# A change to a kernel

A Trainium2 kernel in raw Bass. Each change is traced through the code before it is run; then its result is given, and at the end why.

## The inputs

From the reference program:

~~~python
D_MODEL = 1024
BATCH = 1
SEQ = 512
DEPTH = 1
N_META = 16
BLOCK_Q = 128
A_HEADS = 8
A_HEAD_DIM = 64
A_WIDTH = A_HEADS * A_HEAD_DIM
IDX_HEADS = 8
IDX_DIM = 64
TOPK_MAX = 256
B_HEADS = 8
B_NOPE = 64
B_ROPE = 32
B_V = 64
B_WIDTH = B_HEADS * B_V
Q_LORA = 256
KV_LORA = 128
ROPE_THETA = 10000.0
REL_BUCKETS = 32
REL_MAX_DIST = 128
D_MIX = A_WIDTH + B_WIDTH
IN_SPLITS = (
    A_WIDTH,
    A_WIDTH,
    A_WIDTH,
    A_WIDTH,
    IDX_HEADS * IDX_DIM,
    IDX_DIM,
    IDX_HEADS,
    Q_LORA,
    KV_LORA,
    B_ROPE,
    B_WIDTH,
)
D_IN = sum(IN_SPLITS)
IN_OFFSETS = tuple(int(v) for v in np.cumsum(IN_SPLITS)[:-1])
ALPHA = (2.0 * DEPTH) ** 0.25
BETA = (8.0 * DEPTH) ** -0.25
LN_EPS = 1e-5
RMS_EPS = 1e-6
NEG = float(np.finfo(np.float32).min)
kernel_name = "hymba_dsa_mla_deepnorm"
_drawn_inputs = setup_inputs
def setup_inputs(seed: int = 0) -> dict:
    key = jax.random.key(seed)
    ks = jax.random.split(key, 16)
    f32 = jnp.float32
    nrm = lambda k, shape: jax.random.normal(k, shape, dtype=f32)
    return {
        "x": nrm(ks[0], (BATCH, SEQ, D_MODEL)),
        "meta_tokens": nrm(ks[1], (N_META, D_MODEL)),
        "ln_emb_g": 1.0 + 0.02 * nrm(ks[2], (D_MODEL,)),
        "ln_emb_b": 0.02 * nrm(ks[3], (D_MODEL,)),
        "w_in": nrm(ks[4], (DEPTH, D_MODEL, D_IN)) * D_MODEL ** -0.5,
        "w_uq": nrm(ks[5], (DEPTH, Q_LORA, B_HEADS * (B_NOPE + B_ROPE))) * Q_LORA ** -0.5,
        "q_norm_g": 1.0 + 0.02 * nrm(ks[6], (DEPTH, Q_LORA)),
        "w_ukv": nrm(ks[7], (DEPTH, KV_LORA, B_HEADS * (B_NOPE + B_V))) * KV_LORA ** -0.5,
        "kv_norm_g": 1.0 + 0.02 * nrm(ks[8], (DEPTH, KV_LORA)),
        "rel_bias": 0.2 * nrm(ks[9], (REL_BUCKETS, A_HEADS)),
        "w_out": nrm(ks[10], (DEPTH, D_MIX, D_MODEL)) * (D_MIX ** -0.5) * BETA,
        "ln_post_g": 1.0 + 0.02 * nrm(ks[11], (DEPTH, D_MODEL)),
        "ln_post_b": 0.02 * nrm(ks[12], (DEPTH, D_MODEL)),
    }
def setup_inputs(seed=0):
    import zlib
    import numpy as np
    out = dict(_drawn_inputs(seed))
    spreads = {}
    factors = {'ln_emb_g': 2.732,
     'ln_emb_b': 2.824,
     'q_norm_g': 8.0,
     'kv_norm_g': 8.0,
     'rel_bias': 8.0,
     'ln_post_g': 2.829,
     'ln_post_b': 2.887}
    for name, (base, spread) in spreads.items():
        noise = np.random.default_rng([zlib.crc32(name.encode()), seed]).standard_normal(out[name].shape)
        drawn = base * np.exp(spread * noise) if base else spread * noise
        out[name] = __import__('jax').numpy.asarray(drawn.astype(out[name].dtype))
    for name, factor in factors.items():
        out[name] = (out[name] * factor).astype(out[name].dtype)
    return out
~~~

## The kernel

This version passes the check below. Parts that the changes do not touch are left out, as marked.

~~~python
import math
from contextlib import ExitStack
import concourse.bass as bass
import concourse.mybir as mybir
import numpy as np
F32 = mybir.dt.float32
F32R = mybir.dt.float32r
BF16 = mybir.dt.bfloat16
ALU = mybir.AluOpType
ACT = mybir.ActivationFunctionType
AX_X = mybir.AxisListType.X
P = 128
D = 1024
DC = D // P
META = 16
NQ = 512
T = META + NQ
QT = NQ // P
TILES = [(4, META), (0, P), (1, P), (2, P), (3, P)]
HEADS = 8
HD = 64
PAIRS = HEADS // 2
ROPE = 32
QL = 256
KVL = 128
TOPK = 128
PICKED = TOPK - META
ROUNDS = PICKED // 8
SWAP = [*range(16, 32), *range(16)]
BUCKETS = 32
ALPHA = 2.0 ** 0.25
LN_EPS = 1e-5
RMS_EPS = 1e-6
SCALE_A = HD ** -0.5
SCALE_B = (HD + ROPE) ** -0.5
SCALE_W = HEADS ** -0.5
MASKED = float(2.0 ** 100)
FUTURE = -1e38
TAKEN = -3.4e38
QA, KA, VA, GA, QI, KI, WI, CQ, CKV, KPE, GB = 0, 512, 1024, 1536, 2048, 2560, 2624, 2632, 2888, 3016, 3048
CHUNKS = [(128 * j, min(128, T - 128 * j)) for j in range(5)]
NK = [META + 128 * (i + 1) for i in range(QT)]
POFF = [0, 144, 416, 816]
PW = 1344
SOFF = [800, 0, 1024, 272]
UNITS = [[3, 1, 0], [2]]
CO = [0, 512, 912, 1184, 1328]
IOFF = [896, 1024, 512, 0]
IW = 1280
VECW = 656
RING = 4
RAW = 3
BLOCKS = [("cq", 0), ("cq", 1), ("ckv", 0), ("kk", 0), ("qi", 0), ("qi", 1), ("gate", 0), ("gate", 1), ("qi", 2),
# ... lines 54 to 58 left out
EXTRA = [("out", 4), ("out", 5)]
NB = {b: n for n, b in enumerate(BLOCKS)}
UPQ = [(("uv", 0), 4), (("uqk", 2), 0), (("uqk", 2), 2), (("uqk", 2), 4)]
UPK = [(("uv", 0), 6), (("uv", 0), 7), (("uqk", 2), 6), (("uqk", 2), 7)]
SLOT, PREV = [], []
# ... lines 64 to 73 left out
LOW_BY_DVE = [b in (("out", 0), ("out", 2), ("out", 4)) for b in BLOCKS]
HIGH_BY_DVE = [b in (("cq", 0), ("cq", 1)) for b in BLOCKS]
def last_reader(b):
    kind, n = BLOCKS[b]
    return {"ckv": ("ckv", 0, 1), "kk": ("kk", 0, 1),
            "uqpe": ("qpe", 1, 0), "uv": ("kn", 1, 1), "uqk": ("kn", 3, 1), "va": ("va", n // 2, 4),
            "ka": ("ka", n, 1), "out": ("out", n, 3)}.get(kind, (kind, n, 0))
def schedule():
    order, loaded = [], [0]
    def need(block, extra=0):
        while loaded[0] < len(BLOCKS) and (loaded[0] <= NB[block] or extra):
            prev = PREV[loaded[0]]
            if (prev is not None and ("J",) + last_reader(prev) not in order
                    or BLOCKS[loaded[0]] in EXTRA and ("S", 2 * HEADS - 1) not in order):
                assert loaded[0] > NB[block], (block, BLOCKS[prev])
                break
            extra -= loaded[0] > NB[block]
            order.append(("W", loaded[0]))
            loaded[0] += 1
    def job(kind, n=0, m=0, extra=1):
        block = {"cq": ("cq", 1), "ckv": ("ckv", 0), "kk": ("kk", 0), "qpe": ("uqpe", 0), "uv": ("uv", 0),
                 "qn": UPQ[n % PAIRS][0], "kn": UPK[n % PAIRS][0], "va": ("va", 2 * n + 1)}.get(kind, (kind, n))
        need(block)
        order.append(("J", kind, n, m))
        need(block, extra)
# ... lines 99 to 118 left out
    def pick(count):
        for _ in range(min(count, len(halves))):
            order.append(("TOPK", *halves.pop(0)))
# ... lines 122 to 155 left out
    for g in range(2 * HEADS):
# ... lines 157 to 162 left out
            if g == HEADS - 1:
                jobs = [("qa", 0), ("ka", 0, 0), ("ka", 0, 1)]
        elif more:
            jobs = [("ka", p + 1, 0), ("ka", p + 1, 1)] if g % 2 else [("qa", p + 1)]
        else:
            jobs = [("out", *outs.pop(0)) for _ in range(6 if g % 2 == 0 else 4)]
        pair = (g - 3) // 2 if g >= 3 and g % 2 else None
        late = pair is not None and g >= HEADS - 1 and more or g == HEADS - 1
        order.append(("S", g))
        if g > HEADS and g % 2 and more:
            job(*jobs.pop(0), extra=0)
        order.append(("X", g))
        if g < HEADS:
            pick(1)
        if jobs[0][0] == "qn":
            order.append(("QPE", jobs[0][1]))
            job(*jobs.pop(0), extra=0)
            order[-2:] = order[:-3:-1]
        if pair is not None and not late:
            order += [("PV", pair, 0), ("PV", pair, 1)]
        if g >= HEADS and not more:
            for _ in range(3 if g % 2 == 0 else 2):
                job(*jobs.pop(0))
        order.append(("R", g))
        if HEADS <= g < 2 * HEADS - 2:
            order.append(("FOLD", g - HEADS + 2))
        if g < HEADS and g % 2 == 0:
            pick(1 if g == 0 else 2)
        if g == HEADS - 1:
            assert not halves
            order += [("MASK",), ("BIAS",), ("FOLD", 0), ("FOLD", 1)]
        for n, j in enumerate(jobs):
            if late and n == len(jobs) - 1:
                order.append(("PV", pair, 0))
# ... lines 197 to 220 left out
        job("out", 6, t)
        if t == QT - 1:
            order.append(("LNQ",))
        job("out", 7, t)
        order += [("LNB", t), ("LNC", t)]
    return order
ORDER = schedule()
JOBS = [s[1:] for s in ORDER if s[0] == "J"]
NJ = {j: n for n, j in enumerate(JOBS)}
EMPTY = {"cq": (1, 0), "ckv": (1, 0), "kk": (4, 2), "qi": (1, 1), "gate": (1, 0), "qpe": (0, 2), "uv": (1, 0),
         "qn": (1, 1), "kn": (1, 1), "va": (1, 0), "qa": (2, 2), "ka": (4, 4), "out": (0, 1), "tq": (2, 0)}
BY_ACT, BY_DVE = [0], [0]
for _j in JOBS:
    BY_ACT.append(BY_ACT[-1] + EMPTY[_j[0]][0])
    BY_DVE.append(BY_DVE[-1] + EMPTY[_j[0]][1])
BLOCK_OF = {"cq": lambda n, m: [("cq", 0), ("cq", 1)], "ckv": lambda n, m: [("ckv", 0)],
            "kk": lambda n, m: [("kk", 0)], "qpe": lambda n, m: [("uqpe", 0)], "uv": lambda n, m: [("uv", 0)],
            "qn": lambda n, m: [UPQ[n][0]], "kn": lambda n, m: [UPK[n][0]],
            "va": lambda n, m: [("va", 2 * n), ("va", 2 * n + 1)]}
MIXED = [s[1] for s in ORDER if s[0] == "MIX"]
LAST_JOB = [NJ[last_reader(_b)] for _b in range(len(BLOCKS))]
LAST_IN_JOB = max(n for n, j in enumerate(JOBS) if j[0] not in ("out", "tq"))
TOPK_HALF = [(3,), (0, 1, 2)]
def build(nc, x, meta, ln_emb_g, ln_emb_b, rel_bias, ln_post_g, ln_post_b, weights, gains, onehot, cos_t,
          sin_t, out):
    vec_dram = nc.dram_tensor("bias_vector", (HEADS, VECW), F32, kind="Internal").ap()
    bias_dram = nc.dram_tensor("bias_by_distance", (HEADS, P, VECW), F32, kind="Internal").ap()
    ctx = ExitStack()
    with ctx:
        def sb(name, shape, dt=F32, into=None):
            return (into or ctx).enter_context(nc.sbuf_tensor(name, shape, dt))
        def sem(name):
            return ctx.enter_context(nc.semaphore(name))
        res = sb("res", [P, QT, D])
# ... lines 255 to 278 left out
        mv = sb("mv", [P, 5, 2])
        rstd = sb("rstd", [P, 5])
# ... lines 281 to 319 left out
        post_g, post_b = pr[:, 0, 0:D], pr[:, 1, 0:D]
        oh_sb = iw[0:BUCKETS, 0:VECW]
        vec_sb = mix[0:HEADS, 0:2, :].rearrange("p a n -> p (a n)")[:, 0:VECW]
        ps_s = ctx.enter_context(nc.psum_tensor("ps_s", [P, 1536], F32))
        ps_t = ctx.enter_context(nc.psum_tensor("ps_t", [P, 1024], F32))
        ps_o = ctx.enter_context(nc.psum_tensor("ps_o", [P, 512], F32))
        ps_j = ctx.enter_context(nc.psum_tensor("ps_j", [P, 2, 512], F32))
# ... lines 327 to 336 left out
        post_in = sem("post_in")
# ... lines 338 to 346 left out
        stats = sem("stats")
        root = sem("root")
        xn_done = sem("xn_done")
# ... lines 350 to 354 left out
        shift = sem("shift")
        ln_pool = sem("ln_pool")
        y_pool = sem("y_pool")
# ... lines 358 to 361 left out
        job_mm = sem("job_mm")
        job_act = sem("job_act")
        job_dve = sem("job_dve")
# ... lines 365 to 383 left out
        t_act = sem("t_act")
        t_dve = sem("t_dve")
        o_mm = sem("o_mm")
        o_mix = sem("o_mix")
        mix_h = sem("mix_h")
        mix_l = sem("mix_l")
        ln_s = sem("ln_s")
        y_done = sem("y_done")
        bn_s = sem("bn_s")
        eps = sem("eps")
        kp = sem("kp")
        squared = sem("squared")
        rope_m = sem("rope_m")
        def hbank(c):
            return (ps_s[:, 512:1024], ps_o[:, :], ps_t[:, 512:1024], ps_s[:, 1024:1536])[c % 4]
        def ibank(h, u):
            w = (512, 512, 256)[u]
            if h % 2 == 0:
                return ps_s[:, 512 * u:512 * u + w]
            return ps_o[:, 0:w] if u == 2 else ps_t[:, 512 * u:512 * u + w]
        def vec_bank(n):
            return (ps_s[0:HEADS, 0:512], ps_t[0:HEADS, P:P + VECW - 512])[n]
        def mixed(low_, c):
            if c < 4:
                return (hl if low_ else hh)[:, c, 0:NQ]
            return (mbl if low_ else mbh)[:, c - 4, :]
        def cells(buf, b):
            kind = BLOCKS[b][0]
            rows = 4 if kind == "uqpe" else DC
            cols = {"kk": HD + ROPE + HEADS}.get(kind, P)
            return buf[:, 0:rows, 0:cols]
        def raw_of(b):
            return cells(raw[:, b % RAW, :, :], b)
        def ring_of(high, b):
            buf, slot = (wh if high else wl), SLOT[b]
            if slot >= RING:
                buf, slot = (wxh if high else wxl), slot - RING
            return cells(buf[:, :, slot * P:slot * P + P], b)
        def low_made(eng, b):
            eng.wait_ge(w_low, max(LOW_BY_DVE[:b + 1].count(False), 2))
            if any(LOW_BY_DVE[:b + 1]):
                eng.wait_ge(w_low_dve, LOW_BY_DVE[:b + 1].count(True))
        def slot_free(eng, b):
            if PREV[b] is not None:
                eng.wait_ge(job_mm, LAST_JOB[PREV[b]] + 1)
            if SLOT[b] >= RING:
                eng.wait_ge(s_min, 8 * HEADS)
        def high_made(eng, b):
            if HIGH_BY_DVE[b]:
                eng.wait_ge(w_high_dve, HIGH_BY_DVE[:b + 1].count(True))
            else:
                eng.wait_ge(w_high, HIGH_BY_DVE[:b + 1].count(False))
        def low_part(eng, b, done):
            high_made(eng, b)
            slot_free(eng, b)
            eng.tensor_tensor(ring_of(False, b), raw_of(b), ring_of(True, b).bitcast(F32),
                              ALU.subtract).then_inc(done, 1)
        def high_part(act, b):
            act.wait_ge(raw_in[b % RAW], 16 * (b // RAW + 1))
            slot_free(act, b)
            act.activation(ring_of(True, b), raw_of(b), ACT.Copy).then_inc(w_high, 1)
        def q_free(act, kind, n):
            if kind == "qi" and n >= 2:
                act.wait_ge(i_mm, 3 * (n - 1))
            if kind == "qa":
                act.wait_ge(i_mm, 3 * PAIRS)
                if n >= 2:
                    act.wait_ge(s_mm, 2 * (HEADS + 2 * n - 2))
        def k_free(act, n):
            if n:
                act.wait_ge(s_mm, 2 * (HEADS + 2 * n))
            else:
                act.wait_ge(s_mm, 2 * HEADS)
                act.wait_ge(job_mm, NJ["kn", PAIRS - 1, 1] + 1)
                act.wait_ge(rope_t, 2)
                act.wait_ge(low_dve, 3)
                act.wait_ge(kp, 5)
                act.wait_ge(qpe_in, 32 * PAIRS)
# ... lines 462 to 492 left out
        def _(pool):
# ... lines 494 to 507 left out
            for stage, *arg in ORDER:
                if stage == "W":
                    if arg[0] == 0:
                        pool.wait_ge(w_high_dve, 2)
                        for n in range(0, DC, DC // 2):
                            c = slice(n, n + DC // 2)
                            pool.tensor_tensor(wl[:, c, 0:2 * P].rearrange("p c (b n) -> p b c n", b=2), raw[:, 0:2, c, :],
                                               wh[:, c, 0:2 * P].rearrange("p c (b n) -> p b c n", b=2).bitcast(F32),
                                               ALU.subtract).then_inc(w_low, 1)
                    elif arg[0] > 1 and not LOW_BY_DVE[arg[0]]:
                        low_part(pool, arg[0], w_low)
                elif stage == "RES":
# ... lines 520 to 522 left out
                    if arg[0] % 2 == 0:
                        pool.tensor_tensor(res[:, t, :], res[:, t, :], emb_g, ALU.mult).then_inc(res_done, 1)
                    else:
                        pool.wait_ge(res_done, 2 * t + 1)
                        pool.tensor_tensor(res[:, t, :], res[:, t, :], emb_b, ALU.add).then_inc(res_done, 1)
                elif stage == "KPE":
                    k0, k1 = k_b[HD:HD + ROPE, 0, :], k_b[HD:HD + ROPE, 1, :]
# ... lines 530 to 532 left out
                    pool.wait_ge(tab_in, 32)
                    pool.tensor_tensor(k1, k1, cos_sb[HD:HD + ROPE, :], ALU.mult).then_inc(kp, 1)
                    pool.tensor_tensor(k0, k0, sin_sb[HD:HD + ROPE, :], ALU.mult).then_inc(kp, 1)
                    pool.wait_ge(kp, 3)
                    pool.tensor_tensor(k0, k0, k1, ALU.add).then_inc(kp, 1)
                    pool.wait_ge(kp, 4)
                    pool.tensor_copy(k1, k0).then_inc(kp, 1)
# ... lines 540 to 545 left out
                elif stage == "R":
                    g = arg[0]
                    k = g % 2
                    for n, i in enumerate(UNITS[0] + UNITS[1]):
                        a = pr[:, k, POFF[i]:POFF[i] + NK[i]]
                        if n in (0, 3):
                            pool.wait_ge(r_done, 2 * g + (1 if n == 0 else 2))
                        pool.tensor_scalar(a, a, rden[:, k, n:n + 1], 1.0, ALU.mult, ALU.mult).then_inc(scaled, 1)
                elif stage == "FOLD":
                    h = arg[0]
                    pool.wait_ge(bias_in[h], 16)
                    if h == 0:
                        pool.wait_ge(masked, QT + 1)
                    if h >= 2:
                        pool.wait_ge(s_min, 4 * (HEADS + h - 1))
                    for i in range(QT):
                        s = slice(POFF[i], POFF[i] + NK[i])
                        pool.tensor_tensor(bm[:, h % 2, s], bias[:, h % 4, T - NK[i]:T], mask[:, s],
                                           ALU.add).then_inc(folded, 1)
                elif stage == "LNC" and arg[0] < QT - 1:
                    t = arg[0]
                    y = res[:, t, :]
                    pool.wait_ge(post_in, 32)
                    pool.wait_ge(xn_done, 5 + t + 1)
                    pool.tensor_tensor(y, y, post_g, ALU.mult).then_inc(ln_pool, 1)
                    pool.wait_ge(ln_pool, t + 1)
                    pool.tensor_tensor(y, y, post_b, ALU.add).then_inc(y_pool, 1)
        @block.scalar
        def _(act):
            def spread_bias(h):
                src = bass.AP(bias_dram.tensor, h * P * VECW, [[VECW - 1, P], [1, T]])
                if h >= 4:
                    act.wait_ge(folded, QT * (h - 3))
                act.dma_start(bias[:, h % 4, :], src).then_inc(bias_in[h], 16)
            for n in range(6):
                if n < 5:
                    t, r = TILES[n]
                    act.wait_ge(stats, n + 1)
                    act.activation(rstd[0:r, t:t + 1], mv[0:r, t, 1:2], ACT.Sqrt, bias=eps_ln[0:r, 0:1]).then_inc(root, 1)
                if n:
                    t, r = TILES[n - 1]
                    src = x_meta if t == 4 else res[:, t, :]
                    act.wait_ge(shift, 2 * n)
                    act.activation(src[0:r, :], src[0:r, :], ACT.Identity, bias=nmr[0:r, t:t + 1],
                                   scale=rstd[0:r, t:t + 1]).then_inc(xn_done, 1)
            act.wait_ge(par_in, 32)
            for c in range(DC):
                if c % 2:
                    act.wait_ge(x_t, c + 2)
                    act.activation(hbank(c), hbank(c), ACT.Identity, bias=bcol[:, c:c + 1],
                                   scale=gcol[:, c:c + 1]).then_inc(h_aff_act, 1)
                    act.wait_ge(h_aff_act, c // 2 + 1)
                else:
                    act.wait_ge(h_aff, c // 2 + 1)
                act.activation(hh[:, c, META:T], hbank(c), ACT.Copy).then_inc(h_high, 1)
                if c == 3:
                    high_part(act, 2)
            for stage, *arg in ORDER:
                if stage == "W":
                    if arg[0] >= 3:
                        high_part(act, arg[0])
                elif stage == "J":
                    kind, n, m = arg
                    j = NJ[kind, n, m]
                    bank = ps_j[:, j % 2, :]
                    if EMPTY[kind][0]:
                        act.wait_ge(job_mm, j + 1)
                    if kind == "cq":
                        act.activation(cq_t[:, n, :], bank, ACT.Copy).then_inc(job_act, 1)
                    elif kind == "ckv":
                        act.activation(ckv_t[:, 264 * m:264 * m + 264], bank[:, 0:264], ACT.Copy).then_inc(job_act, 1)
                    elif kind == "kk":
                        for v in range(2):
                            act.activation(ki[HD * v:HD * v + HD, 0, 264 * m:264 * m + 264], bank[0:HD, 0:264],
# ... lines 620 to 625 left out
                    elif kind == "qi":
                        q_free(act, kind, n)
                        act.activation(qs[:, n % 2, 0, :], bank, ACT.Copy, scale=SCALE_A).then_inc(job_act, 1)
                    elif kind == "qa":
                        q_free(act, kind, n)
                        for e in range(2):
                            act.activation(qs[0:HD, n % 2, e, :], bank[HD * e:HD * e + HD, :], ACT.Copy,
                                           scale=-SCALE_A).then_inc(job_act, 1)
                    elif kind == "gate":
                        if n == 0:
# ... lines 636 to 640 left out
                    elif kind == "qn":
                        if n:
                            act.wait_ge(s_mm, 4 * n)
                        act.activation(q_b[0:HD, 0, :], bank[0:HD, :], ACT.Copy, scale=-SCALE_B).then_inc(job_act, 1)
                    elif kind == "kn":
                        if n:
# ... lines 647 to 696 left out
                elif stage == "SS":
                    act.wait_ge(ss_mm, 2)
                    for m in range(2):
                        act.activation(rkv[:, 264 * m:264 * m + 264], ps_s[:, 512 + 512 * m:776 + 512 * m], ACT.Sqrt,
                                       bias=eps_rms[:, 0:1], scale=1.0 / KVL).then_inc(root, 1)
                elif stage == "CAST" and arg[0] == 0:
                    for c in range(2):
# ... lines 704 to 708 left out
                elif stage == "WI":
                    act.wait_ge(wi_mm, 1)
                    act.activation(wi[:, :, :], ps_o[:, 0:QT * HEADS].rearrange("p (t h) -> p t h", t=QT),
                                   ACT.Copy, scale=SCALE_W).then_inc(wi_cp, 1)
                elif stage == "I":
                    h = arg[0]
# ... lines 715 to 720 left out
                elif stage == "X":
                    g = arg[0]
                    k = g % 2
                    for n, i in enumerate(UNITS[0] + UNITS[1]):
                        act.wait_ge(s_min, 4 * g + (3 if n < 3 else 4))
                        if n == 0 and 2 <= g <= HEADS:
                            act.wait_ge(job_mm, NJ["tq", g - 2, 0] + 1)
                        if n == 0 and g >= 2:
                            act.wait_ge(r_done, 2 * (g - 1))
# ... lines 730 to 737 left out
                elif stage == "TP":
# ... lines 739 to 741 left out
                    if g >= 2:
                        act.wait_ge(o_mm, g // 2)
                    act.activation(pt[:, k, 0:512], ps_t[:, 0:512], ACT.Copy).then_inc(t_act, 1)
                elif stage == "MIX":
                    c = arg[0]
                    act.wait_ge(o_mix, PAIRS + 1 + c if c < 4 else c - 3)
                    if c < 4:
                        act.wait_ge(job_mm, LAST_IN_JOB + 1)
                    else:
                        act.wait_ge(o_mm, PAIRS)
                    act.activation(mixed(False, c), mix[:, c, :], ACT.Copy).then_inc(mix_h, 1)
                elif stage == "LNB":
                    t = arg[0]
                    act.wait_ge(stats, 5 + t + 1)
                    act.activation(rstd[:, t:t + 1], mv[:, t, 1:2], ACT.Sqrt, bias=eps_ln[:, 0:1]).then_inc(root, 1)
                    if t < QT - 1:
                        act.wait_ge(shift, 10 + 2 * t + 2)
                        y = res[:, t, :]
                        act.activation(y, y, ACT.Identity, bias=nmr[:, t:t + 1], scale=rstd[:, t:t + 1]).then_inc(xn_done, 1)
        @block.vector
        def _(dve):
            dve.memset(eps_ln[:, :], LN_EPS).then_inc(eps, 1)
            dve.memset(eps_rms[:, :], RMS_EPS).then_inc(eps, 1)
            dve.wait_ge(eps, 2)
            for n in range(6):
# ... lines 767 to 772 left out
                if n:
                    u, q = TILES[n - 1]
                    dve.wait_ge(root, n)
                    dve.reciprocal(rstd[0:q, u:u + 1], rstd[0:q, u:u + 1]).then_inc(shift, 1)
                if n < 5:
                    dve.wait_ge(bn_s, 2 * n + 2)
                    dve.bn_aggr(mv[0:r, t, :], st[0:r, t, :, :].rearrange("p a b -> p (a b)")).then_inc(stats, 1)
                if n:
                    dve.wait_ge(shift, 2 * n - 1)
                    dve.scalar_tensor_tensor(out=nmr[0:q, u:u + 1], in0=mv[0:q, u, 0:1], scalar=-1.0,
                                             in1=rstd[0:q, u:u + 1], op0=ALU.mult, op1=ALU.mult).then_inc(shift, 1)
            mt = iw[:, 1024:1024 + P].rearrange("p (c n) -> p c n", c=DC)
            pm = ps_t[:, 0:P].rearrange("p (c n) -> p c n", c=DC)
            dve.wait_ge(par_in, 32)
            dve.wait_ge(x_t, 1)
            dve.tensor_tensor(mt, pm, gcol[:, :].unsqueeze(2).broadcast_to((P, DC, META)), ALU.mult).then_inc(meta_s, 1)
            dve.wait_ge(meta_s, 1)
            dve.tensor_tensor(mt, mt, bcol[:, :].unsqueeze(2).broadcast_to((P, DC, META)), ALU.add).then_inc(meta_s, 1)
            dve.wait_ge(meta_s, 2)
            dve.tensor_copy(hh[:, :, 0:META], mt).then_inc(meta_s, 1)
            dve.wait_ge(meta_s, 3)
            dve.tensor_tensor(hl[:, :, 0:META], mt, hh[:, :, 0:META].bitcast(F32), ALU.subtract).then_inc(meta_s, 1)
            for n in range(2):
                dve.wait_ge(raw_in[n], 16)
                dve.tensor_copy(ring_of(True, n), raw_of(n)).then_inc(w_high_dve, 1)
            for n in range(DC + 1):
                if n < DC and n % 2 == 0:
                    dve.wait_ge(x_t, n + 2)
                    dve.tensor_scalar(hbank(n), hbank(n), gcol[:, n:n + 1], bcol[:, n:n + 1], ALU.mult,
                                      ALU.add).then_inc(h_aff, 1)
                if n:
                    c = n - 1
                    dve.wait_ge(h_high, c + 1)
                    dve.tensor_tensor(hl[:, c, META:T], hbank(c), hh[:, c, META:T].bitcast(F32),
                                      ALU.subtract).then_inc(h_low, 1)
            for stage, *arg in ORDER:
                if stage == "W":
                    if LOW_BY_DVE[arg[0]]:
                        low_part(dve, arg[0], w_low_dve)
                elif stage == "J":
                    kind, n, m = arg
                    j = NJ[kind, n, m]
                    bank = ps_j[:, j % 2, :]
                    if EMPTY[kind][1]:
                        dve.wait_ge(job_mm, j + 1)
                    if kind == "cq":
                        dve.wait_ge(job_act, BY_ACT[j + 1])
                        dve.tensor_tensor(cq_sq[:, n, :], cq_t[:, n, :], cq_t[:, n, :], ALU.mult).then_inc(squared, 1)
                    elif kind == "ckv":
                        s = slice(264 * m, 264 * m + 264)
                        dve.wait_ge(job_act, BY_ACT[j + 1])
                        dve.tensor_tensor(ckv_sq[:, s], ckv_t[:, s], ckv_t[:, s], ALU.mult).then_inc(squared, 1)
                    elif kind == "kk":
                        dve.wait_ge(job_act, BY_ACT[j] + 2)
                        s = slice(264 * m, 264 * m + 264)
                        for v in range(2):
                            dve.tensor_tensor(ki[HD * v:HD * v + HD, 1, s], bank[0:HD, 0:264],
                                              ki[HD * v:HD * v + HD, 0, s].bitcast(F32),
                                              ALU.subtract).then_inc(job_dve, 1)
                    elif kind == "qi":
                        dve.wait_ge(job_act, BY_ACT[j] + 1)
                        dve.scalar_tensor_tensor(out=qs[:, n % 2, 1, :], in0=bank, scalar=SCALE_A,
                                                 in1=qs[:, n % 2, 0, :].bitcast(F32), op0=ALU.mult,
                                                 op1=ALU.subtract).then_inc(job_dve, 1)
                    elif kind == "qa":
                        for e in range(2):
                            dve.wait_ge(job_act, BY_ACT[j] + e + 1)
                            dve.scalar_tensor_tensor(out=qs[HD:P, n % 2, e, :], in0=bank[HD * e:HD * e + HD, :],
                                                     scalar=-SCALE_A,
                                                     in1=qs[0:HD, n % 2, e, :].bitcast(F32),
                                                     op0=ALU.mult, op1=ALU.subtract).then_inc(job_dve, 1)
                    elif kind == "qpe":
                        dve.wait_ge(tab_in, 32)
                        dve.wait_ge(normed, 3)
                        if n:
                            dve.wait_ge(rope_t, n)
                        dve.stream_shuffle(tmp[:, 1, :], bank, SWAP).then_inc(job_dve, 1)
                        dve.scalar_tensor_tensor(out=tmp[:, 0, :], in0=bank, scalar=-SCALE_B, in1=cos_sb[:, META:T],
                                                 op0=ALU.mult, op1=ALU.mult).then_inc(job_dve, 1)
                        dve.wait_ge(job_dve, BY_DVE[j + 1])
                        dve.scalar_tensor_tensor(out=tmp[:, 1, :], in0=tmp[:, 1, :], scalar=-SCALE_B,
                                                 in1=sin_sb[:, META:T], op0=ALU.mult, op1=ALU.mult).then_inc(rope_m, 1)
                        dve.wait_ge(rope_m, n + 1)
                        dve.tensor_tensor(qpe[:, n, :], tmp[:, 0, :], tmp[:, 1, :], ALU.add).then_inc(rope_t, 1)
                    elif kind == "qn":
                        if n:
                            dve.wait_ge(s_mm, 4 * n)
                        dve.tensor_scalar(q_b[0:HD, 1, :], bank[HD:P, :], -SCALE_B, None, ALU.mult).then_inc(job_dve, 1)
                    elif kind == "kn":
                        if n:
                            dve.wait_ge(s_mm, 4 * n)
                        dve.tensor_copy(k_b[0:HD, 1, 264 * m:264 * m + 264], bank[HD:P, 0:264]).then_inc(job_dve, 1)
                    elif kind == "ka":
                        s = slice(264 * m, 264 * m + 264)
# ... lines 867 to 929 left out
                elif stage == "MASK":
                    for half in range(2):
                        dve.wait_ge(topk[half], 2 * len(TOPK_HALF[half]) * ROUNDS)
                    for i in range(QT):
                        dve.tensor_scalar(mask[:, POFF[i] + META:POFF[i] + NK[i]],
                                          iw[:, IOFF[i]:IOFF[i] + P * (i + 1)], TAKEN, MASKED, ALU.is_gt,
                                          ALU.mult).then_inc(masked, 1)
                    dve.wait_ge(masked, QT)
                    dve.tensor_tensor(mask[:, 0:144], mask[:, 0:144], causal[:, :], ALU.add).then_inc(masked, 1)
                elif stage == "S":
                    g = arg[0]
# ... lines 941 to 945 left out
                    if g >= HEADS:
                        dve.wait_ge(job_mm, NJ["tq", g - 2, 0] + 1)
                    n = 0
                    for u, tiles in enumerate(UNITS):
# ... lines 950 to 968 left out
                elif stage == "TP":
# ... lines 970 to 977 left out
                    sm = ps_t[0:META, 896:1024].rearrange("p (i c) -> p i c", i=QT)[:, :, META:2 * META]
                    for i in range(QT):
                        last = dve.tensor_copy(pt[0:META, k, CO[i + 1]:CO[i + 1] + META], sm[:, i, :])
                    last.then_inc(t_dve, 1)
                elif stage == "PV" and arg[1]:
                    c = (arg[0] + PAIRS) % DC
                    dve.wait_ge(o_mm, arg[0] + 1)
                    dve.wait_ge(job_act, BY_ACT[NJ["gate", c, 0] + 1])
                    dve.tensor_tensor(mix[:, c, :], ps_o[:, :], mix[:, c, :], ALU.mult).then_inc(o_mix, 1)
                elif stage == "MIX":
                    c = arg[0]
                    dve.wait_ge(mix_h, MIXED.index(c) + 1)
                    if c >= 4:
                        dve.wait_ge(masked, QT + 1)
                        dve.wait_ge(rope_t, 2)
                    dve.tensor_tensor(mixed(True, c), mix[:, c, :], mixed(False, c).bitcast(F32),
                                      ALU.subtract).then_inc(mix_l, 1)
                elif stage == "LNA":
                    t = arg[0]
                    dve.wait_ge(job_dve, BY_DVE[NJ["out", 5, t] + 1])
                    if t < QT - 1:
                        dve.bn_stats(st[:, t, 0, :], res[:, t, 0:512]).then_inc(bn_s, 1)
                    else:
                        for n in range(2):
                            dve.bn_stats(st4[:, n, :], res[:, t, 256 * n:256 * n + 256]).then_inc(bn_s, 1)
                elif stage == "LNQ":
                    dve.wait_ge(job_dve, BY_DVE[NJ["out", 6, QT - 1] + 1])
                    dve.bn_stats(st4[:, 2, :], res[:, QT - 1, 512:768]).then_inc(bn_s, 1)
                elif stage == "LNB" and arg[0] < QT - 1:
                    t = arg[0]
                    dve.wait_ge(job_dve, BY_DVE[NJ["out", 7, t] + 1])
                    dve.bn_stats(st[:, t, 1, :], res[:, t, 512:1024]).then_inc(bn_s, 1)
                    dve.wait_ge(bn_s, 10 + 2 * t + 2)
                    dve.bn_aggr(mv[:, t, :], st[:, t, :, :].rearrange("p a b -> p (a b)")).then_inc(stats, 1)
                    dve.wait_ge(root, 8 + t + 1)
                    dve.reciprocal(rstd[:, t:t + 1], rstd[:, t:t + 1]).then_inc(shift, 1)
                    dve.wait_ge(shift, 10 + 2 * t + 1)
                    dve.scalar_tensor_tensor(out=nmr[:, t:t + 1], in0=mv[:, t, 0:1], scalar=-1.0,
                                             in1=rstd[:, t:t + 1], op0=ALU.mult, op1=ALU.mult).then_inc(shift, 1)
                elif stage == "LNB":
                    t = QT - 1
                    dve.wait_ge(job_dve, BY_DVE[NJ["out", 7, t] + 1])
                    dve.bn_stats(st4[:, 3, :], res[:, t, 768:1024]).then_inc(bn_s, 1)
                    dve.wait_ge(bn_s, 10 + 2 * t + 4)
                    dve.bn_aggr(mv[:, t, :], st4[:, :, :].rearrange("p a b -> p (a b)")).then_inc(stats, 1)
                    dve.wait_ge(post_in, 32)
                    dve.wait_ge(stats, 5 + QT)
                    for n in range(2):
                        y = res[:, t, 512 * n:512 * n + 512]
                        dve.scalar_tensor_tensor(out=y, in0=y, scalar=mv[:, t, 0:1], in1=post_g[:, 512 * n:512 * n + 512],
                                                 op0=ALU.subtract, op1=ALU.mult).then_inc(ln_s, 1)
                    dve.wait_ge(root, 8 + t + 1)
                    dve.reciprocal(rstd[:, t:t + 1], rstd[:, t:t + 1]).then_inc(shift, 1)
                    dve.wait_ge(shift, 10 + 2 * t + 1)
                    for n in range(2):
                        y = res[:, t, 512 * n:512 * n + 512]
                        dve.wait_ge(ln_s, n + 1)
                        dve.scalar_tensor_tensor(out=y, in0=y, scalar=rstd[:, t:t + 1], in1=post_b[:, 512 * n:512 * n + 512],
                                                 op0=ALU.mult, op1=ALU.add).then_inc(y_done, 1)
        @block.tensor
        def _(pe):
            pe.wait_ge(made, 2)
            pe.wait_ge(xn_done, 1)
            for c in range(DC):
                last = pe.transpose(ps_t[:, c * META:(c + 1) * META], x_meta[:, c * P:(c + 1) * P],
# ... lines 1043 to 1046 left out
            for n, (a, b) in enumerate([(0, 512), (512, VECW)]):
                if n:
                    pe.wait_ge(meta_s, 1)
                pe.matmul(vec_bank(n), rb[:, :], oh_sb[:, a:b], start=True, stop=True).then_inc(vec_mm, 1)
            pe.wait_ge(xn_done, 5)
            def spread(c):
                for t in range(QT):
                    last = pe.transpose(hbank(c)[:, t * P:(t + 1) * P], res[:, t, c * P:(c + 1) * P], ident[:, :])
                last.then_inc(x_t, 1)
# ... lines 1056 to 1058 left out
            pe.wait_ge(meta_s, 4)
            def passes(dst, weights, states, rows, flip=False, ready=None, part=(True, True)):
                (wa, wb), (ha, hb) = weights, states
                n, count = 0, 3 * len(rows)
                for r in rows:
                    if ready:
                        ready(r)
                    for w, h in ((wa, ha), (wa, hb), (wb, ha)):
                        a, b = (h(r), w(r)) if flip else (w(r), h(r))
                        last = pe.matmul(dst, a, b, start=n == 0 and part[0], stop=n == count - 1 and part[1])
                        n += 1
                return last
            def both(high, low_, f):
                return (lambda r: f(high, r)), (lambda r: f(low_, r))
            def output_part(n, m, start, end):
                high, low_, s = wh, wl, SLOT[NB["out", n]] * P
                if s >= RING * P:
                    high, low_, s = wxh, wxl, s - RING * P
                base = 4 if n < 4 else 0
                def ready(i):
                    pe.wait_ge(mix_h, MIXED.index(base + i) + 1)
                    pe.wait_ge(mix_l, MIXED.index(base + i) + 1)
                dst = ps_j[:, NJ["out", n, m] % 2, 0:256].rearrange("p (a n) -> p a n", a=2)
                return passes(dst, both(high, low_, lambda x, i: x[:, 2 * i:2 * i + 2, s:s + P]),
                              both(False, True, lambda x, i: mixed(x, base + i)[:, m * P:m * P + P]), range(start, end),
                              flip=True, ready=ready if n in (0, 4, 5) and m == 0 else None, part=(start == 0, end == 4))
            for stage, *arg in ORDER:
                if stage == "EARLY":
                    n = 4 + arg[0]
                    j = NJ["out", n, 0]
                    high_made(pe, NB["out", n])
                    low_made(pe, NB["out", n])
                    pe.wait_ge(job_act, BY_ACT[j - 1])
                    pe.wait_ge(job_dve, BY_DVE[j - 1])
                    output_part(n, 0, 0, 3)
                elif stage == "J":
                    kind, n, m = arg
                    j = NJ[kind, n, m]
                    bank = ps_j[:, j % 2, :]
                    if kind == "tq":
                        pe.wait_ge(job_act, BY_ACT[j - 1])
                        pe.wait_ge(job_dve, BY_DVE[j - 1])
                        for i, (t, c) in enumerate([(2, 2), (3, 2), (3, 3)]):
                            a = POFF[t] + P * c
                            last = pe.transpose(bank[:, i * P:(i + 1) * P], pr[:, n % 2, a:a + P], ident[:, :])
                        last.then_inc(job_mm, 1)
                        continue
                    b = max(NB[x] for x in BLOCK_OF.get(kind, lambda n, m, k=kind: [(k, n)])(n, m))
# ... lines 1107 to 1127 left out
                            pe.wait_ge(h_low, DC)
                            for k in range(2):
                                for w, x in ((wh, hh), (wl, hh), (wh, hl)):
                                    last = pe.matmul(ps_j[:, k, :], w[:, DC - 1, k * P:k * P + P], x[:, DC - 1, META:T],
                                                     start=False, stop=x is hl)
                                last.then_inc(job_mm, 1)
                        continue
                    high_made(pe, b)
                    low_made(pe, b)
                    if j >= 2:
                        pe.wait_ge(job_act, BY_ACT[j - 1])
                        if BY_DVE[j - 1]:
                            pe.wait_ge(job_dve, BY_DVE[j - 1])
                    s = SLOT[first] * P
                    if kind in ("va", "out"):
                        w = 256
                        if kind == "out":
                            early = n in (4, 5) and m == 0
                            last = output_part(n, m, 3 if early else 0, 4)
# ... lines 1147 to 1189 left out
                elif stage == "WI":
                    pe.wait_ge(job_act, BY_ACT[NJ["kk", 0, 1] + 1])
                    for t in range(QT):
                        last = pe.transpose(ps_o[:, HEADS * t:HEADS * t + HEADS], wit[:, t * P:(t + 1) * P],
# ... lines 1194 to 1310 left out
        elif kind in ("uqpe", "uv", "uqk"):
# ... lines 1312 to 1329 left out
def tables():
    half = BUCKETS // 2
    k = np.arange(VECW)
    dist = np.maximum(np.where(k <= T, NK[-1] - P - k, NK[-1] - P + VECW - k), 0)
    far = half + (np.log(np.maximum(dist, 1).astype(np.float32) / np.float32(half))
                  / np.float32(math.log(128 / half)) * np.float32(BUCKETS - half)).astype(np.int32)
    bucket = np.where(dist < half, dist, np.minimum(far, BUCKETS - 1))
    onehot = (np.arange(BUCKETS)[:, None] == bucket[None, :]).astype(np.float32)
    freq = np.float32(10000.0) ** (-np.arange(0, ROPE, 2, dtype=np.float32) / np.float32(ROPE))
    ang = np.arange(T, dtype=np.float32)[None, :] * freq.astype(np.float32)[:, None]
    cos, sin = np.cos(ang), np.sin(ang)
    return onehot, np.tile(np.concatenate([cos, cos]), (4, 1)), np.tile(np.concatenate([-sin, sin]), (4, 1))
NAMES = ["x", "meta_tokens", "ln_emb_g", "ln_emb_b", "rel_bias", "ln_post_g", "ln_post_b"]
def kernel(**inputs):
# ... lines 1344 to 1353 left out
    args = [nc.dram_tensor(n, a.shape, mybir.dt.from_np(a.dtype), kind="ExternalInput").ap()
            for n, a in arrays.items()]
    out = nc.dram_tensor("out", (1, NQ, D), F32, kind="ExternalOutput").ap()
# ... lines 1357 to 1360 left out
~~~

## The check

Each version is built for the chip and then run in the instruction-level simulator with its race detector on. The run must end, and the outputs must be finite and agree with the reference within bounds. A version can fail by a data race, a semaphore race, a deadlock, NaN or inf, wrong values, a read of memory that it has not written, or a refusal by the build. The simulator fills memory that was never written with NaN and refuses most reads of bytes that still belong to an earlier tile.

## Change 1, to the kernel above

~~~diff
--- before.py
+++ after.py
@@ -169,6 +169,8 @@
         pair = (g - 3) // 2 if g >= 3 and g % 2 else None
         late = pair is not None and g >= HEADS - 1 and more or g == HEADS - 1
         order.append(("S", g))
+        if HEADS + 2 <= g < HEADS + 6:
+            order.append(("MIXL", 4 + g - HEADS - 2))
         if g > HEADS and g % 2 and more:
             job(*jobs.pop(0), extra=0)
         order.append(("X", g))
@@ -182,8 +184,10 @@
             order += [("PV", pair, 0), ("PV", pair, 1)]
         if g >= HEADS and not more:
             for _ in range(3 if g % 2 == 0 else 2):
-                job(*jobs.pop(0))
+                job(*jobs.pop(0), extra=int(g % 2 == 0))
         order.append(("R", g))
+        if g == 2 * HEADS - 1:
+            need(BLOCKS[0], 1)
         if HEADS <= g < 2 * HEADS - 2:
             order.append(("FOLD", g - HEADS + 2))
         if g < HEADS and g % 2 == 0:
@@ -227,6 +231,9 @@
 ORDER = schedule()
 JOBS = [s[1:] for s in ORDER if s[0] == "J"]
 NJ = {j: n for n, j in enumerate(JOBS)}
+TAIL = min(n for n, j in enumerate(JOBS) if j[0] == "out" and j[1] >= 4)
+def tail_bank(j):
+    return (j - TAIL) % 4 if j >= TAIL else None
 EMPTY = {"cq": (1, 0), "ckv": (1, 0), "kk": (4, 2), "qi": (1, 1), "gate": (1, 0), "qpe": (0, 2), "uv": (1, 0),
          "qn": (1, 1), "kn": (1, 1), "va": (1, 0), "qa": (2, 2), "ka": (4, 4), "out": (0, 1), "tq": (2, 0)}
 BY_ACT, BY_DVE = [0], [0]
@@ -392,6 +399,7 @@
         bn_s = sem("bn_s")
         eps = sem("eps")
         kp = sem("kp")
+        centred = sem("centred")
         squared = sem("squared")
         rope_m = sem("rope_m")
         def hbank(c):
@@ -401,6 +409,10 @@
             if h % 2 == 0:
                 return ps_s[:, 512 * u:512 * u + w]
             return ps_o[:, 0:w] if u == 2 else ps_t[:, 512 * u:512 * u + w]
+        def job_bank(j):
+            if tail_bank(j) in (2, 3):
+                return ps_t[:, 512 * tail_bank(j) - 1024:512 * tail_bank(j) - 512]
+            return ps_j[:, (TAIL + tail_bank(j)) % 2 if j >= TAIL else j % 2, :]
         def vec_bank(n):
             return (ps_s[0:HEADS, 0:512], ps_t[0:HEADS, P:P + VECW - 512])[n]
         def mixed(low_, c):
@@ -562,6 +574,12 @@
                         s = slice(POFF[i], POFF[i] + NK[i])
                         pool.tensor_tensor(bm[:, h % 2, s], bias[:, h % 4, T - NK[i]:T], mask[:, s],
                                            ALU.add).then_inc(folded, 1)
+                elif stage == "LNC" and arg[0] == QT - 2:
+                    t = arg[0]
+                    y = res[:, t, :]
+                    pool.wait_ge(post_in, 32)
+                    pool.wait_ge(xn_done, 5 + t + 1)
+                    pool.tensor_tensor(y, y, post_b, ALU.add).then_inc(y_pool, 1)
                 elif stage == "LNC" and arg[0] < QT - 1:
                     t = arg[0]
                     y = res[:, t, :]
@@ -607,7 +625,7 @@
                 elif stage == "J":
                     kind, n, m = arg
                     j = NJ[kind, n, m]
-                    bank = ps_j[:, j % 2, :]
+                    bank = job_bank(j)
                     if EMPTY[kind][0]:
                         act.wait_ge(job_mm, j + 1)
                     if kind == "cq":
@@ -754,7 +772,12 @@
                     t = arg[0]
                     act.wait_ge(stats, 5 + t + 1)
                     act.activation(rstd[:, t:t + 1], mv[:, t, 1:2], ACT.Sqrt, bias=eps_ln[:, 0:1]).then_inc(root, 1)
-                    if t < QT - 1:
+                    if t == QT - 2:
+                        act.wait_ge(centred, 2)
+                        act.wait_ge(shift, 10 + 2 * t + 1)
+                        y = res[:, t, :]
+                        act.activation(y, y, ACT.Identity, scale=rstd[:, t:t + 1]).then_inc(xn_done, 1)
+                    elif t < QT - 2:
                         act.wait_ge(shift, 10 + 2 * t + 2)
                         y = res[:, t, :]
                         act.activation(y, y, ACT.Identity, bias=nmr[:, t:t + 1], scale=rstd[:, t:t + 1]).then_inc(xn_done, 1)
@@ -812,7 +835,7 @@
                 elif stage == "J":
                     kind, n, m = arg
                     j = NJ[kind, n, m]
-                    bank = ps_j[:, j % 2, :]
+                    bank = job_bank(j)
                     if EMPTY[kind][1]:
                         dve.wait_ge(job_mm, j + 1)
                     if kind == "cq":
@@ -984,7 +1007,7 @@
                     dve.wait_ge(o_mm, arg[0] + 1)
                     dve.wait_ge(job_act, BY_ACT[NJ["gate", c, 0] + 1])
                     dve.tensor_tensor(mix[:, c, :], ps_o[:, :], mix[:, c, :], ALU.mult).then_inc(o_mix, 1)
-                elif stage == "MIX":
+                elif stage == "MIXL" or stage == "MIX" and arg[0] < 4:
                     c = arg[0]
                     dve.wait_ge(mix_h, MIXED.index(c) + 1)
                     if c >= 4:
@@ -1009,8 +1032,17 @@
                     dve.bn_stats(st[:, t, 1, :], res[:, t, 512:1024]).then_inc(bn_s, 1)
                     dve.wait_ge(bn_s, 10 + 2 * t + 2)
                     dve.bn_aggr(mv[:, t, :], st[:, t, :, :].rearrange("p a b -> p (a b)")).then_inc(stats, 1)
+                    if t == QT - 2:
+                        dve.wait_ge(post_in, 32)
+                        dve.wait_ge(stats, 5 + t + 1)
+                        for n in range(2):
+                            y = res[:, t, 512 * n:512 * n + 512]
+                            dve.scalar_tensor_tensor(out=y, in0=y, scalar=mv[:, t, 0:1], in1=post_g[:, 512 * n:512 * n + 512],
+                                                     op0=ALU.subtract, op1=ALU.mult).then_inc(centred, 1)
                     dve.wait_ge(root, 8 + t + 1)
                     dve.reciprocal(rstd[:, t:t + 1], rstd[:, t:t + 1]).then_inc(shift, 1)
+                    if t == QT - 2:
+                        continue
                     dve.wait_ge(shift, 10 + 2 * t + 1)
                     dve.scalar_tensor_tensor(out=nmr[:, t:t + 1], in0=mv[:, t, 0:1], scalar=-1.0,
                                              in1=rstd[:, t:t + 1], op0=ALU.mult, op1=ALU.mult).then_inc(shift, 1)
@@ -1028,7 +1060,7 @@
                                                  op0=ALU.subtract, op1=ALU.mult).then_inc(ln_s, 1)
                     dve.wait_ge(root, 8 + t + 1)
                     dve.reciprocal(rstd[:, t:t + 1], rstd[:, t:t + 1]).then_inc(shift, 1)
-                    dve.wait_ge(shift, 10 + 2 * t + 1)
+                    dve.wait_ge(shift, 10 + 2 * t)
                     for n in range(2):
                         y = res[:, t, 512 * n:512 * n + 512]
                         dve.wait_ge(ln_s, n + 1)
@@ -1078,7 +1110,7 @@
                 def ready(i):
                     pe.wait_ge(mix_h, MIXED.index(base + i) + 1)
                     pe.wait_ge(mix_l, MIXED.index(base + i) + 1)
-                dst = ps_j[:, NJ["out", n, m] % 2, 0:256].rearrange("p (a n) -> p a n", a=2)
+                dst = job_bank(NJ["out", n, m])[:, 0:256].rearrange("p (a n) -> p a n", a=2)
                 return passes(dst, both(high, low_, lambda x, i: x[:, 2 * i:2 * i + 2, s:s + P]),
                               both(False, True, lambda x, i: mixed(x, base + i)[:, m * P:m * P + P]), range(start, end),
                               flip=True, ready=ready if n in (0, 4, 5) and m == 0 else None, part=(start == 0, end == 4))
@@ -1094,7 +1126,7 @@
                 elif stage == "J":
                     kind, n, m = arg
                     j = NJ[kind, n, m]
-                    bank = ps_j[:, j % 2, :]
+                    bank = job_bank(j)
                     if kind == "tq":
                         pe.wait_ge(job_act, BY_ACT[j - 1])
                         pe.wait_ge(job_dve, BY_DVE[j - 1])
@@ -1134,7 +1166,12 @@
                         continue
                     high_made(pe, b)
                     low_made(pe, b)
-                    if j >= 2:
+                    if j >= TAIL + 4:
+                        pe.wait_ge(job_dve, BY_DVE[j - 3])
+                    elif tail_bank(j) in (2, 3):
+                        pe.wait_ge(t_act, 2 * HEADS)
+                        pe.wait_ge(t_dve, 2 * HEADS)
+                    elif j >= 2:
                         pe.wait_ge(job_act, BY_ACT[j - 1])
                         if BY_DVE[j - 1]:
                             pe.wait_ge(job_dve, BY_DVE[j - 1])
~~~

### Trace

1. The diff, hunk by hunk:
- `schedule`: adds `("MIXL", 4..7)` after `("S", 10..13)`; the jobs inside g=14 keep `extra=1`, those inside g=15 get `extra=0`; adds `need(BLOCKS[0], 1)` after `("R", 15)`.
- `TAIL`, `tail_bank`, `job_bank`: output jobs from `TAIL` on rotate over two `ps_j` banks and the two halves of `ps_t`.
- New semaphore `centred`.
- Pool `LNC` for t=2 only adds `post_b`. ACT `LNB` for t=2 scales without `nmr`. DVE `LNB` for t=2 subtracts the mean and multiplies by `post_g`, then skips `nmr`.
- DVE t=3: the wait on `shift` goes from 17 to 16.
- DVE low parts of c=4..7 move from `MIX` to `MIXL`.
- ACT, DVE, `output_part` and PE take their bank from `job_bank`; PE waits change for tail jobs.

2. Bank map. Job `TAIL` has tail_bank 0, giving `ps_j[:, TAIL % 2]`, the same as `j % 2`. `TAIL+1` gives `(TAIL+1) % 2`, again the same. `TAIL+2` gives `ps_t[:, 0:512]`, `TAIL+3` gives `ps_t[:, 512:1024]`, and `TAIL+4` returns to the bank of `TAIL`. Each is one whole 2 KiB bank and the output uses 256 fp32 columns of it. Writer and reader both compute `job_bank(j)` from the same j, so they agree.

3. Does a reused tail bank wait for its reader? `TAIL+4` waits `job_dve >= BY_DVE[TAIL+1]`, the increments of jobs 0..TAIL, so the evacuation of `TAIL` is complete. A middle job, TAIL+9, waits `BY_DVE[TAIL+6]`, covering jobs through TAIL+5, its bank's previous user. The last job follows the same form. `out` has `EMPTY` (0, 1), so dropping the ACT wait removes no reader among output jobs. This closes on `BY_DVE[j - 3]`.

4. `TAIL` and `TAIL+1` keep the old wait through `elif j >= 2`: `BY_DVE[j - 1]` covers jobs through j-2, the previous user of the parity bank. EARLY writes the same banks under the same waits. Could EARLY for `("out", 5, 0)` use a different bank from before? If its job is `TAIL+1`, no. The lines placing it are left out; two partial sums parked in two parity banks with plain j-2 waits are consistent with adjacent jobs. Both EARLY and its completion use `job_bank(NJ["out", n, m])`, so even another index keeps the two parts in one bank.

5. First use of `ps_t` by jobs. ACT reads `ps_t[:, 0:512]` and increments `t_act` once per TP: 16 over 16 units. DVE's last small copy from `ps_t[0:META, 896:1024]` increments `t_dve`. The wait is 16 on both. Could `t_dve` reach 16 early? The printed line gives one increment per TP; its preceding lines are left out. With one increment per unit, 16 means the last unit is evacuated, and DVE is strict FIFO as the Trainium skill's PSUM page has it. No printed stage after the last TP writes `ps_t`. Collision per bank is excluded because both readers have ended before PE writes. TP(15) must precede the tail on PE; PV of the last pair and mixed chunk 3 depend on it, and outputs n>=4 need that chunk. A full job at `TAIL+2` starts after those.

6. Accumulation flags: each output group starts with `start=n == 0 and part[0]`; EARLY starts the group and the later part continues without start. Only one group lives in each bank, so no clear hits another. The `ps_t` banks receive a fresh start matmul. Closed.

7. `MIXL`. DVE waits `mix_h >= MIXED.index(c) + 1`, then writes the low part and increments `mix_l`. PE waits `mix_l >= MIXED.index(base + i) + 1`, so low parts must be finished in `MIXED` order. MIXL runs 4, 5, 6, 7 at g=10..13. MIX of c<4 on ACT waits `job_mm >= LAST_IN_JOB + 1`, the last `ka` at g=13, queued after S(13), hence after MIXL 7. So 4..7 come before 0..3 on DVE. The MIX placement is in left-out lines of `schedule`; an order 4,5,6,7 matches.

8. Can MIXL deadlock? ACT's MIX for c>=4 needs `o_mm >= 4`, PV of pair 3, queued at g=9, and `o_mix >= c - 3`, from DVE's PV at g=9 or earlier. MIXL 4 stands after S(10), so DVE has already issued its PV work. If MIX is queued around g=9..12, its inputs are ready. Even a MIX one unit later sits behind X(10), which needs `s_min` from S(10), already issued before MIXL. The exact position is left out and no printed line forms a cycle. The consumer at g=14 comes after MIXL 7.

9. Bytes of `mixed(True, 4..7)`: the moved code keeps the waits on `masked` and `rope_t`, and delaying the write relaxes no earlier reader. `mix[:, c, :]` is read later, but its writers for c>=4 are the gate and the PV multiplication, both earlier. Closed.

10. Weight schedule. Can `need` now assert or leave a block missing? `job` still calls `need(block)` with the block itself, and the assertion only concerns demanded blocks; loading later gives the previous reader more time. `need(BLOCKS[0], 1)` has `NB`=0, below `loaded`, so it loads one block or breaks harmlessly. It stands after S(15), so `EXTRA` blocks qualify. `w_high`, `w_low` counts follow block order, which is unchanged. EARLY needs the W of out 4 and 5: g=15 still offers one load plus those of the two remaining jobs. EARLY's own position is left out; this is the residual risk.

11. LN tile 2, counts. `shift`: 10 from the embedding, t=0 makes 12, t=1 makes 14, t=2 now one, 15, t=3 makes 16. ACT waits `10 + 2*2 + 1` = 15, and DVE t=3 waits `10 + 2*3` = 16. Both match. `root` still grows once per tile. `stats` is 8 when centring begins, exactly `5 + t + 1`.

12. LN tile 2, ordering. `bn_stats` reads of `res` are complete through `bn_s >= 16`. Both centring writes signal `centred`; ACT waits for 2 before its in-place scale, and for the reciprocal. Pool waits `xn_done >= 8` and `post_in`. DVE waits `post_in >= 32` before reading `post_g`. The result is ((y - mean) * g) * rstd + b, the same function. `y_pool` still rises by one at t=2; `ln_pool` is waited only at 1 and 2.

13. Can the tile 2 handshake cycle? ACT t=2 raises `root` before waiting on `centred`; DVE centres without needing `root`, then waits `root >= 11`. DVE t=3 waits for `root` 12, raised after ACT's t=2 scale, whose needs DVE has already issued. No cycle. `continue` only skips the unused `nmr`.

14. Operands: `scalar_tensor_tensor` has both tensors in SBUF starting at partition 0, the same quadrant. ACT Identity with a pointer scale and no bias adds zero; the Trainium skill's ScalarE page allows immediate or pointer operands.

15. No failure is found. The riskiest new access is the PE write of `TAIL+2` and `TAIL+3` into `ps_t`, closed by the waits `t_act` and `t_dve` at `2 * HEADS`. The remaining doubt lies in the omitted MIX and EARLY placement. The forecast is a pass.

Verdict before the run: it passes the check (chance of passing: 80 in 100).

### Result

The version passed the check. It also gave the right result on a Trainium2 chip.

## Why change 1 passed

A near version failed with a data race:

~~~text
PsumBankConflict: PSUM bank conflict (core 0): PE WRITE(ps_j) and the earlier DVE READ(ps_j) both use PSUM bank 6, partitions 0-31, and nothing orders them: the earlier instruction is DVE instruction #516 and engine PE is only synchronized with DVE instructions through #515.
[cut]
~~~

From that version to this one:

~~~diff
--- before.py
+++ after.py
@@ -413,5 +413,5 @@
             if tail_bank(j) in (2, 3):
                 return ps_t[:, 512 * tail_bank(j) - 1024:512 * tail_bank(j) - 512]
-            return ps_j[:, tail_bank(j) if j >= TAIL else j % 2, :]
+            return ps_j[:, (TAIL + tail_bank(j)) % 2 if j >= TAIL else j % 2, :]
         def vec_bank(n):
             return (ps_s[0:HEADS, 0:512], ps_t[0:HEADS, P:P + VECW - 512])[n]
~~~

The riskiest point is the hand-over from plain parity banks to the four-bank rotation at `TAIL`. `TAIL` and `TAIL+1` fall through to `elif j >= 2`, whose wait `BY_DVE[j - 1]` covers the evacuations of jobs up to j-2 only. The EARLY stage uses the same count. That is enough only if the bank's previous user is j-2 or an earlier job. The line `return ps_j[:, (TAIL + tail_bank(j)) % 2 if j >= TAIL else j % 2, :]` keeps that true for both jobs.

The near version indexed `ps_j` by `tail_bank(j)` itself. For even `TAIL` both expressions are identical, so its failure implies that `TAIL` is odd. Job `TAIL` then took half 0, just used by job `TAIL-1`, whose reader is not covered by the wait.

The message fits. Counting banks in the printed allocation order gives `ps_s` 0 to 2, `ps_t` 3 and 4, `ps_o` 5 and `ps_j` 6 and 7, so bank 6 is half 0. PE was synchronized only through #515, while #516 reads the bank. The message names no job; likely #516 evacuates `TAIL-1`, and PE writes the first tail group, in EARLY or in its job.

From `TAIL+4` on, `BY_DVE[j - 3]` covers j-4. The first use of `ps_t` waits for 16 on `t_act` and `t_dve`. The deciding rule, ordering two engines on one bank, comes from the message and the Trainium skill's PSUM page.

The trace in hindsight. The forecast was right. Step 2 decided it together with step 4: the `ps_j` half stays `j % 2` for `TAIL` and `TAIL+1`, and the old wait covers job j-2. The steps did not work out the parity of `TAIL`, which the near version's message shows to be odd. The trace ranked the `ps_t` writes as riskiest; the near failure lay in `ps_j`. The counts in steps 3, 11, 12 and 13 recompute: `shift` 15 and 16, `stats` 8, `bn_s` 16, `root` 11. Steps 4, 5, 7, 8 and 10 rested partly on left-out lines for EARLY, TP, MIX and PV placement. The pass settles for this run the doubts about MIX order, deadlock and weight loading; the separate chip run gave the right result.

To carry over. When a bank rotation is joined to an older parity scheme, check for the first jobs of the new one that the bank's previous user is a job their inherited wait covers, for both parities of the starting index.
